# A change to a kernel

A Trainium2 kernel in raw Bass. Each change is traced through the code before it is run; then its result is given, and at the end why.

## The inputs

From the reference program:

~~~python
D_MODEL = 1024
BATCH = 1
SEQ = 512
DEPTH = 2
HEAD_DIM = 64
A_HEADS = 8
B_HEADS = 4
DILATED_CONFIGS = ((128, 1), (512, 4), (2048, 16))
MAX_WINDOW = 2048
Q_BLOCK = 128
A_WIDTH = A_HEADS * HEAD_DIM
B_QK_WIDTH = B_HEADS * 2 * HEAD_DIM
B_V_WIDTH = B_HEADS * 2 * HEAD_DIM
ATTN_IN = 3 * A_WIDTH + 2 * B_QK_WIDTH + B_V_WIDTH
ATTN_OUT = A_WIDTH + B_V_WIDTH
ATTN_SPLITS = (A_WIDTH, 2 * A_WIDTH, 3 * A_WIDTH, 3 * A_WIDTH + B_QK_WIDTH, 3 * A_WIDTH + 2 * B_QK_WIDTH)
LRU_WIDTH = D_MODEL
LRU_BLOCKS = 8
LRU_BLOCK_WIDTH = LRU_WIDTH // LRU_BLOCKS
LRU_C = 8.0
REC_CONV = 4
FFN_DIM = 3 * D_MODEL
FFN_CONV = 3
N_EVEN = (DEPTH + 1) // 2
N_ODD = DEPTH // 2
NORM_EPS = 1e-6
NEG_INF = -1e30
CHUNK = 64
A_HEADS_2 = 4
A_W = A_HEADS_2 * HEAD_DIM
A_LEFT_CHUNKS = 8
A_MAX_REL = 128
B_Q_LORA = 256
B_KV_LORA = 128
B_NOPE = 64
B_ROPE = 32
B_V = 64
ROPE_THETA = 10000.0
C_HEADS = 4
C_W = C_HEADS * HEAD_DIM
FORGET_BIAS_MEAN = 3.0
CONV_CH = 256
CONV_K = 31
N_BRANCH = 4
def setup_inputs(seed=0):
    out = dict(first_inputs(seed))
    for name, value in second_inputs(seed + 1).items():
        if name != "x":
            out[name + "_2"] = value
    return out
def setup_inputs(seed=0):
    import zlib
    import numpy as np
    out = dict(_drawn_inputs(seed))
    spreads = {}
    factors = {'a_q_norm': 8.0,
     'a_k_norm': 8.0,
     'b_q_norm': 3.624,
     'b_k_norm': 3.981,
     'b_sub_norm': 3.399,
     'b_lam_q1': 8.0,
     'rec_norm': 4.439,
     'rec_gate_a_b': 8.0,
     'rec_gate_x_b': 8.0,
     'ffn_conv_b': 4.51,
     'b_gate_2': 8.0,
     'rel_bias_2': 5.346,
     'g_q_lat_2': 8.0,
     'g_kv_lat_2': 8.0,
     'b_dw_2': 4.952,
     'g_conv_ln_2': 9.099,
     'b_conv_ln_2': 26.928,
     'b_forget_2': 34.472,
     'g_ffn_2': 2.755}
    for name, (base, spread) in spreads.items():
        noise = np.random.default_rng([zlib.crc32(name.encode()), seed]).standard_normal(out[name].shape)
        drawn = base * np.exp(spread * noise) if base else spread * noise
        out[name] = __import__('jax').numpy.asarray(drawn.astype(out[name].dtype))
    for name, factor in factors.items():
        out[name] = (out[name] * factor).astype(out[name].dtype)
    return out
~~~

## The kernel

This version passes the check below. Parts that the changes do not touch are left out, as marked.

~~~python
import math
from contextlib import ExitStack
import numpy as np
import concourse.bass as bass
from concourse import mybir
F32 = mybir.dt.float32
F32R = mybir.dt.float32r
I32 = mybir.dt.int32
ALU = mybir.AluOpType
ACT = mybir.ActivationFunctionType
P = 128
S = 512
# ... lines 13 to 15 left out
NRAW = 3
WIDE = 6
NETWORK = ((0, 8), (8, 16), (16, 24))
MIXED = (((0, 8), (8, 16), (16, 24), (24, 32)), ((0, 8), (8, 16), (16, 32)))
NPAIR = 3
# ... lines 21 to 27 stand in the diff
class Signal:
    def __init__(self, sem):
        self.sem, self.n, self.at = sem, 0, {}
    def tick(self, *events, by=1):
        self.n += by
        for event in events:
            self.at[event] = self.n
        return self.sem, by
class Blank:
    def then_inc(self, sem, by):
        pass
    def wait_ge(self, sem, value):
        pass
# ... lines 41 to 47 left out
    def wait_ge(self, signal, event=None):
        value = signal.n if event is None else signal.at[event] if self.counted else signal.at.get(event, 0)
        if self.seen.get(signal, 0) < value:
            self.seen[signal] = value
            self.on.wait_ge(signal.sem, value)
# ... lines 53 to 94 left out
def program(nc, x_in, small_in, fixed_in, heads_in, rel_in, pos_in, out):
    lay, nsmall = small_layout()
    ctx = ExitStack()
    with ctx:
# ... lines 99 to 112 left out
        hid = sb("hid", [P, 32, S], F32R)
# ... lines 114 to 120 left out
        tmp = sb("tmp", [P, 10, S])
        rp = sb("rp", [P, S])
        rt = sb("rt", [P, S])
# ... lines 124 to 129 left out
        banks = [ctx.enter_context(nc.psum_tensor(f"ps{i}", [P, S], F32)) for i in range(8)]
# ... lines 131 to 145 left out
        sp8, s1, s2, s3, s4 = (spb[:, i, :] for i in range(5))
# ... lines 147 to 158 left out
        product = signal("product")
# ... lines 160 to 162 left out
        high = signal("high")
# ... lines 164 to 167 left out
        low = signal("low")
        summed = signal("summed")
        inverse = signal("inverse")
        scaled = signal("scaled")
# ... lines 172 to 175 left out
        taps = signal("taps")
        vec = signal("vec")
# ... lines 178 to 208 left out
        def whole(w):
            kind, i = sources[w]
# ... lines 211 to 227 left out
        def put_group(key, name, layer, c0, k0):
# ... lines 229 to 245 left out
            freed[n21] = [(added, (key, "s3"))]
            freed[n22] = [(added, (key, "s1")), (w_low, place[key, "a22"])]
            freed[n12] = [(w_low, place[key, "a12"]), (added, (key, "s4"))]
        hid_flat = hid[:].rearrange("p a b -> p (a b)")
# ... lines 250 to 256 left out
            return hid_flat[:, at + 2048:at + 2816], hid_flat[:, at + 2816:at + 3584]
        def plain_hidden(k):
            return hi_lo(hid, k - 1 if k else 15)
        def network_banks(c):
# ... lines 261 to 266 stand in the diff
                steps += [("up", i, c) for c in range(c0 + (i > 0), c1)]
                if i + 1 < len(parts):
                    steps.append(("up", i + 1, c1))
                steps.append(("down", i, None))
            return steps
        extra = tmp[:, 0:2, :].rearrange("p a b -> p (a b)")[:, 0:768]
        def mat(name, layer, c0, kn=8, segs=None, lead=()):
            return [(name, (layer,) + lead, P * k, segs or [(c0, c0 + P)]) for k in range(kn)]
# ... lines 275 to 277 left out
        for c in range(8):
            y["first", c] = (hid[:, 8 * (c // 4) + c % 4, :], hid[:, 8 * (c // 4) + 4 + c % 4, :])
        for layer in range(2):
            for c, pair in enumerate([(hid[:, 0, :], hid[:, 2, :]), (hid[:, 1, :], hid[:, 3, :]), hi_lo(hid, 12),
# ... lines 282 to 284 left out
        def attention_steps(stage, units, beside, behind=None):
# ... lines 286 to 341 left out
        after = unit_steps(3)
# ... lines 343 to 345 left out
        for p, n, after in ((3, 3, unit_steps(4)), (4, 6, unit_steps(5)), (5, 10, vb_steps(0))):
# ... lines 347 to 354 left out
        after = unit_steps(7)
# ... lines 356 to 423 left out
        def tensor(T):
# ... lines 425 to 576 left out
            def qk(p, i, j):
                kind, half = pairs[p]
# ... lines 579 to 656 left out
            def group_of_products(key, name, layer, c0, k0, inner, places):
                if (key, "a11") not in place:
                    put_group(key, name, layer, c0, k0)
                kind, L = key[0], key[1]
                for m in PRODUCTS:
                    w, q = place[key, m], OPERAND[m]
                    T.wait_ge(w_low, w)
                    for p in range(2):
# ... lines 665 to 668 left out
                        elif m == "a12":
                            T.wait_ge(resid, (key, "a11", p))
                        elif m == "s3":
                            T.wait_ge(resid, (key, "s2", p))
                        elif m == "s4":
                            T.wait_ge(resid, (key, "s1", p))
                        else:
                            T.wait_ge(resid, (key, "s3", p))
                        for i in range(4):
                            c = inner + 2 * i
                            if q < 2:
                                T.wait_ge(low, ("hid_a", kind, L, c))
                            elif q < 4:
                                T.wait_ge(low, ("hid_b", kind, L, c + 1))
                            else:
                                T.wait_ge(low, ("hid_e", kind, L, c + 1))
# ... lines 685 to 693 left out
                        last.then_inc(*product.tick((key, m, p), *([("slab", w)] if p else [])))
# ... lines 695 to 707 left out
            def network(L, m):
                at_slab["ring"], at_slab["since"] = WIDE, len(raw_slot)
                at_slab["guard"] = [] if L else [(turned, ("first", 31, 0))]
                for what, part, c in in_turn(NETWORK):
                    if what == "up":
                        for half in range(2):
                            bank = (2 * c + half) % 6
# ... lines 715 to 721 stand in the diff
                        for g in range(2):
                            group_of_products(("down", L, part, g), "ffn_w_down", L, 512 * g, 8 * part, 8 * part,
                                              network_banks(8 * part + 8))
                    else:
                        for o in range(8):
                            bank = (0, 1, 2, 3)[o % 4]
                            linear(bank, ("down", L, 2, o), mat("ffn_w_down", L, P * o, 24)[16:24],
                                   [plain_hidden(k) for k in range(8)], lambda k: T.wait_ge(low, ("hid", L, 16 + k)))
                            free[bank] = (resid, ("down", L, 2, o))
                at_slab["ring"] = NRAW
            network(0, 1)
            def rec_x(c):
                bank = 2 * (c % 2) + 1
                linear(bank, ("rec_x", c), mat("rec_w_in", 0, 1024 + P * c), xr, x_chunk(2))
                free[bank] = (taps, ("rec", c))
# ... lines 737 to 740 left out
            def rec_1(c):
                pair = hi_lo(hid, 8 + c % 2)
                for bank, name, gate in ((4, "rec_a", "rec_gate_a_w"), (5, "rec_i", "rec_gate_x_w")):
                    linear(bank, (name, c), [(gate, (0, c), 0, [(0, P)])], [pair], lambda k: T.wait_ge(low, ("rec_x", c)))
                free[4], free[5] = (act, ("rec_a", c)), (vec, ("rec_g", c))
            def y_rec(k):
                if k < 6:
                    T.wait_ge(pool, ("rec_y", k))
                else:
                    T.wait_ge(low, ("rec_y", k))
# ... lines 751 to 772 left out
            def hybrid(L):
# ... lines 774 to 777 left out
                def plain(key, c0=0, segs=None):
# ... lines 779 to 784 left out
                def gated(n, c):
# ... lines 786 to 788 left out
                    linear(b2, ("proj", L, n, c), [("w_branch_2", (L, n), P * k, [(P * c, P * c + P)]) for k in range(2)],
                           [y[L, 2 * n], y[L, 2 * n + 1]], lambda k: T.wait_ge(low, ("y", L, 2 * n + k)))
# ... lines 791 to 795 left out
                for what, a in steps2:
# ... lines 797 to 801 left out
                    elif what == "latent_norms":
                        for which, lhs in enumerate((mean256, mean128)):
                            bk = next_bank(("latent_norm", L, which))
                            T.wait_ge(low, ("latent", L, which))
# ... lines 806 to 811 left out
                    elif what == "b_key":
# ... lines 813 to 816 left out
                        linear(bk, ("b_key", L, a), [("w_ukv_2", (L,), 0, [(128 * h, 128 * h + 64) for h in (2 * a, 2 * a + 1)])],
                               lat[2:3], lambda k: T.wait_ge(low, ("lat", L, 2)))
                        free[bk] = (vec, ("b_key", L, a))
                    elif what == "b_query":
                        q0 = 96 * a
                        bk = next_bank(("b_query", L, a))
                        linear(bk, ("b_query", L, a), [("w_uq_2", (L,), P * k, [(q0, q0 + 96), (q0 + 80, q0 + 96),
                                                                              (q0 + 64, q0 + 80)]) for k in range(2)],
                               lat[0:2], lambda k: T.wait_ge(low, ("lat", L, k)))
                        free[bk] = (vec, ("b_query", L, a))
                    elif what == "b_values":
# ... lines 828 to 834 left out
                        for half in range(2):
# ... lines 836 to 846 left out
                            t.then_inc(*product.tick(*done))
# ... lines 848 to 852 left out
                    elif what == "conv_mean":
                        T.wait_ge(low, ("conv_sum", L))
# ... lines 855 to 857 left out
                    elif what == "conv_var":
                        T.wait_ge(low, ("conv_square", L))
# ... lines 860 to 866 left out
                    elif what == "score":
                        u, c = a // NB, a // NB % 2
                        lanes = []
                        for k in range(2):
                            o = 64 * k
                            if u < 2:
                                if a % NB == 0:
                                    T.wait_ge(scaled, ("c_head", L, c))
                                    T.wait_ge(scaled, ("c_head", L, 2 + c))
# ... lines 876 to 884 left out
                            else:
                                p0 = 64 * k + 32 * c
                                if a % NB == 0:
                                    T.wait_ge(scaled, ("c_head", L, 4 + c))
                                    T.wait_ge(scaled, ("c_head", L, 6 + c))
# ... lines 890 to 907 left out
                for o in range(8):
                    bank = (0, 1, 2, 3)[o % 4]
                    linear(bank, ("w_o", L, o), mat("w_o_2", L, P * o), [(hid[:, k, :], hid[:, 16 + k, :]) for k in range(8)],
                           lambda k: T.wait_ge(low, ("merged", L, k)))
                    free[bank] = (resid, ("w_o", L, o))
                at_slab["ring"], at_slab["since"] = WIDE, len(raw_slot)
                at_slab["guard"] = [(turned, (L, 23, 0)), (turned, (L, 23, 1))]
                for what, part, c in in_turn(MIXED[L]):
                    c0, c1 = MIXED[L][part]
# ... lines 917 to 923 stand in the diff
                        for g in range(2):
                            group_of_products(("down2", L, part, g), "w_down_2", L, 512 * g, c0, c0, mixed_banks(c1))
                    else:
                        for o in range(8 - L):
                            bank = (0, 1, 2, 3)[o % 4]
                            linear(bank, ("down2", L, part, o), mat("w_down_2", L, P * o, 32)[c0:c1],
                                   [plain_hidden(k) for k in range(c1 - c0)],
                                   lambda k: T.wait_ge(low, ("hid2", L, c0 + k)))
                            free[bank] = (resid, ("down2", L, part, o))
# ... lines 933 to 935 left out
            def last_product(half, between):
# ... lines 937 to 939 left out
                for k in range(16):
# ... lines 941 to 949 left out
                    T.wait_ge(low, ("hid2", 1, 16 + k))
# ... lines 951 to 956 left out
                last.then_inc(*product.tick(group + (half,)))
# ... lines 958 to 989 left out
        def scalar(A):
            ac = A.on
            high_done = {"n": 0}
            def slab_high(n):
                kind, i = sources[n]
# ... lines 995 to 998 left out
                if n >= NPAIR:
                    A.wait_ge(product, ("slab", n - NPAIR))
# ... lines 1001 to 1070 left out
            def qk(p, i, j):
# ... lines 1072 to 1075 left out
                A.wait_ge(product, ("qk", p, i))
                if p:
                    A.wait_ge(summed, ("qk", p - 1, i))
                ac.activation(tmp[:, 4 + i, :], banks[pair_banks[p][i]][:], ACT.Square).then_inc(*squared.tick(("qk", p, i)))
# ... lines 1080 to 1082 left out
            def qk_turn(p):
                kind, half = pairs[p]
# ... lines 1085 to 1088 left out
            def values_out(group, event, bank0, dst):
                for b in (1, 3):
                    A.wait_ge(product, (group, "block", b))
# ... lines 1092 to 1107 left out
            for what, a in steps0:
# ... lines 1109 to 1114 left out
                elif what == "vb":
# ... lines 1116 to 1118 left out
                    if j:
                        A.wait_ge(product, ("vb", half, i))
# ... lines 1121 to 1126 left out
                elif what == "mix":
# ... lines 1128 to 1130 left out
                    else:
                        if a > 4:
                            A.wait_ge(mean, ("sub", a - 1))
                        ac.activation(tmp[:, 1, :], banks[4][:], ACT.Square).then_inc(*squared.tick(("sub", a)))
                elif what == "submean":
                    A.wait_ge(mean, ("sub", a))
                    if a > 4:
                        A.wait_ge(low, ("y", "first", a - 1))
# ... lines 1139 to 1147 left out
                if o:
                    square_chunk(1, o - 1)
            square_chunk(1, 7)
            def pair_high(kind, L, c, b):
                if c % 2 == 0:
# ... lines 1153 to 1161 stand in the diff
                    weights((key, f))
                    if f in between:
                        between[f]()
            def softplus():
                A.wait_ge(vec, "softplus_in")
                ac.activation(s2, s2, ACT.Exp, scale=-1.0).then_inc(*act.tick("softplus"))
            def network(L, m):
# ... lines 1169 to 1175 stand in the diff
                        A.wait_ge(vec, ("hid", L, c))
                        take_high(plain_hidden(c - 16)[0], g, ("hid", L, c))
                behind = None
                for what, part, c in in_turn(NETWORK):
                    if what == "up":
                        ahead = part > 0 and c == NETWORK[part][0]
                        for half in range(2):
                            ch, j = c + 24 * half, 2 * c + half
                            weights(("up", L, c, half))
                            if c == 0 and half == 0:
                                root(m)
# ... lines 1187 to 1198 stand in the diff
                                *act.tick(("up", L, c, half)))
                            if half == 0 and behind is not None:
                                if behind > 8:
                                    A.wait_ge(product, (("down", L, (behind - 1) // 8 - 1, 1), "a22", 1))
# ... lines 1203 to 1209 stand in the diff
                        if (L, c) == (0, 11):
                            softplus()
                        if (L, c) == (1, 13):
                            A.wait_ge(vec, "angles")
# ... lines 1214 to 1220 stand in the diff
                        for o in range(8):
                            weights(("down", L, 2, o))
                            if o:
                                square_chunk(m + 1, o - 1)
                        square_chunk(m + 1, 7)
            network(0, 1)
            def rec_gate(c):
                A.wait_ge(scaled, ("rec_g", c))
                ac.activation(att[:, c, :], banks[2 * (c % 2)][:], ACT.Gelu_apprx_tanh).then_inc(*act.tick(("rec_g", c)))
            def rec_in(c):
                A.wait_ge(scaled, ("rec_x", c))
                ac.activation(att[:, 8 + c, :], banks[2 * (c % 2) + 1][:], ACT.Identity, bias=col("rec_conv_b", c),
                              scale=col("rec_conv_w", 4 * c + 3)).then_inc(*act.tick(("rec_x", c)))
            def rec_high(c):
                A.wait_ge(taps, ("rec", c))
# ... lines 1236 to 1238 left out
            def rec_1(c):
                e = ring(c)[0]
                A.wait_ge(product, ("rec_a", c))
# ... lines 1242 to 1244 left out
                A.wait_ge(product, ("rec_i", c))
# ... lines 1246 to 1252 left out
            def rec_exp(c):
                e = ring(c)[0]
                A.wait_ge(act, ("rec_t", c))
                ac.activation(e, e, ACT.Exp, bias=s1[:, c:c + 1], scale=s1[:, c:c + 1]).then_inc(*act.tick(("rec_e", c)))
# ... lines 1257 to 1341 left out
            def hybrid(L):
# ... lines 1343 to 1355 left out
                for what, a in steps2:
# ... lines 1357 to 1359 left out
                    elif what == "latent":
                        weights(("latent", L, a))
                        A.wait_ge(scaled, ("latent", L, a))
                        ac.activation(att[:, 11 + a, :], att[:, 8 + a, :], ACT.Square).then_inc(*squared.tick(("latent", L, a)))
# ... lines 1364 to 1385 left out
                    elif what == "b_key":
                        weights(("b_key", L, a))
                        A.wait_ge(product, ("b_key", L, a))
                        copy(att[0:64, 13 + 2 * a, :], banks[bank_of["b_key", L, a]][64:128, :], ("b_key", L, a))
                    elif what == "b_values":
                        weights(("b_values", L))
                        A.wait_ge(product, ("b_values", L, 1))
                        copy(att[:, 21, :], banks[bank_of["b_values", L, 1]][:], ("b_values", L, 1))
                    elif what == "b_query":
                        weights(("b_query", L, a))
                        A.wait_ge(product, ("b_query", L, a))
                        copy(att[0:64, 8 + a, :], banks[bank_of["b_query", L, a]][0:64, :], ("b_query", L, a))
                    elif what == "d_input":
                        c, half = a
                        weights(("d", L, c, half))
                        if half:
                            A.wait_ge(scaled, ("d", L, c))
# ... lines 1403 to 1413 left out
                    elif what == "conv_square":
                        for c in range(2):
                            A.wait_ge(vec, ("centred", L, c))
                            ac.activation(tmp[:, 1 + c, :], dcon[:, c, :], ACT.Square).then_inc(*squared.tick(("conv", L, c)))
# ... lines 1418 to 1449 left out
                for c in range(8):
                    gated(3, c)
                    A.wait_ge(vec, ("gated_sum", L, 3, c))
                    take_high(hid[:, c, :], att[:, 8 + c, :], ("merged", L, c))
                m = 5 + 2 * L
                for o in range(8):
                    weights(("w_o", L, o))
                    if o:
                        square_chunk(m, o - 1)
# ... lines 1459 to 1465 stand in the diff
                        A.wait_ge(act, ("up2", L, c))
                        take_high(plain_hidden(c - plain)[0], b, ("hid2", L, c))
                behind = None
                for what, part, c in in_turn(MIXED[L]):
                    c0, c1 = MIXED[L][part]
                    if what == "up":
                        ahead = part > 0 and c == c0
                        weights(("up2", L, c))
                        if c == 0:
# ... lines 1475 to 1490 stand in the diff
                        behind = None
                    else:
                        for o in range(8):
                            weights(("down2", L, part, o))
# ... lines 1495 to 1500 left out
            for half in range(2):
# ... lines 1502 to 1504 left out
                ac.activation(tmp[:, 2, cols], hT[:, 7, cols], ACT.Square).then_inc(*squared.tick(("last", half)))
# ... lines 1506 to 1513 left out
        def vector(V):
# ... lines 1515 to 1517 left out
            def take_low(pair, src, event):
                V.wait_ge(high, event)
                ve.tensor_tensor(pair[1], src, pair[0].bitcast(F32), ALU.subtract).then_inc(*low.tick(event))
            def chunk(m, c):
                gname, g0 = gains[m]
                hi, lo = xr[c]
                if gname:
                    V.wait_ge(high, ("x", m, c))
                    ve.scalar_tensor_tensor(out=lo, in0=hT[:, c, :], scalar=col(gname, g0 + c), in1=hi.bitcast(F32),
                                            op0=ALU.mult, op1=ALU.subtract).then_inc(*low.tick(("x", m, c)))
# ... lines 1528 to 1544 left out
            def residuals(at, group, m, name=None):
                for o in range(8):
                    event = (name or group) + (o,)
                    V.wait_ge(product, group + (o,))
# ... lines 1549 to 1558 left out
            def slab_sums(upto):
                while sums_done["n"] < min(upto, len(sources)):
# ... lines 1561 to 1570 left out
                    if f in ("s2", "s4"):
                        V.wait_ge(added, (key, "s1" if f == "s2" else "s2"))
# ... lines 1573 to 1576 left out
            def pair_difference(kind, L, c, b):
                first, second = slice(0, 256), slice(256, 512)
                ve.tensor_tensor(b[:, second], b[:, first], b[:, second], ALU.subtract).then_inc(*vec.tick(("t1", kind, L, c)))
            def pair_sums(kind, L, c, b, other):
                first, second, t2 = slice(0, 256), slice(256, 512), extra[:, 0:256]
                ve.scalar_tensor_tensor(out=t2, in0=other[:, second], scalar=-1.0, in1=b[:, second], op0=ALU.mult,
                                        op1=ALU.subtract).then_inc(*vec.tick(("t2", kind, L, c)))
                V.wait_ge(vec, ("t2", kind, L, c))
                ve.scalar_tensor_tensor(out=extra[:, 256:512], in0=t2, scalar=-1.0, in1=other[:, first], op0=ALU.mult,
                                        op1=ALU.subtract).then_inc(*vec.tick(("t3", kind, L, c)))
                ve.scalar_tensor_tensor(out=extra[:, 512:768], in0=t2, scalar=-1.0, in1=b[:, first], op0=ALU.mult,
                                        op1=ALU.subtract).then_inc(*vec.tick(("t4", kind, L, c)))
# ... lines 1589 to 1596 left out
            def group_sums(key, places, between):
                first, second = slice(0, 256), slice(256, 512)
                g = key[3]
                def onto(o, cols, bank, op, *events):
                    V.wait_ge(resid, last_sum[o])
                    wide = cols == slice(0, S)
                    dst = hT[:, o, cols].rearrange("p (a b) -> p a b", b=256) if wide else hT[:, o, cols]
                    src = banks[bank][:, 0:256].unsqueeze(1).to_broadcast([P, 2, 256]) if wide else banks[bank][:, 0:256]
                    ve.tensor_tensor(dst, dst, src, op).then_inc(*resid.tick(*events))
                    last_sum[o] = events[0]
                for f in PRODUCTS:
                    for p in range(2):
                        o1, o2, bank = 4 * g + 2 * p, 4 * g + 2 * p + 1, places[2 * REGION[f] + p]
                        V.wait_ge(product, (key, f, p))
                        if f == "a11":
                            onto(o2, slice(0, S), bank, ALU.subtract, (key, "a11x", p))
                            onto(o1, second, bank, ALU.add, (key, "a11", p))
                        elif f == "s1":
                            onto(o2, second, bank, ALU.subtract, (key, f, p))
                        elif f == "s2":
                            onto(o1, second, bank, ALU.add, (key, f, p))
                        elif f == "a12":
                            onto(o1, first, bank, ALU.add, (key, f, p))
                        elif f == "s3":
                            onto(o2, second, bank, ALU.subtract, (key, f, p))
                        elif f == "s4":
                            onto(o1, second, bank, ALU.add, (key, f, p))
                        else:
                            onto(o2, first, bank, ALU.subtract, (key, f, p))
                    sums_for((key, f))
                    if f in between:
                        between[f]()
# ... lines 1629 to 1748 left out
            def qk_turn(p):
                kind, half = pairs[p]
# ... lines 1751 to 1821 left out
            def softplus():
# ... lines 1823 to 1826 left out
                ve.tensor_tensor(s2, apar, s1, ALU.max).then_inc(*vec.tick("softplus_in"))
# ... lines 1828 to 1837 left out
            def angles():
# ... lines 1839 to 1851 left out
                c1 = 6.28125
                c2 = float(np.float32(2 * math.pi - c1))
                c2 = float(np.frombuffer((np.frombuffer(np.float32(c2).tobytes(), np.uint32) & 0xFFFFF000).tobytes(), np.float32)[0])
                c3 = 2 * math.pi - c1 - c2
                for cc in (c1, c2, c3):
# ... lines 1857 to 1860 left out
                V.wait_ge(step)
                ve.tensor_scalar(ang, ang, -3.1415925, None, ALU.max).then_inc(*vec.tick("angles"))
            def network(L, m):
                wc = lay["ffn_conv_w"][0] + 144 * L
# ... lines 1865 to 1873 stand in the diff
                        take_low(plain_hidden(c - 16), g, ("hid", L, c))
                behind = None
                for what, part, c in in_turn(NETWORK):
                    if what == "up":
                        for half in range(2):
# ... lines 1879 to 1881 left out
                            scale(j % 6, ("up", L, c, half), m, ("up", L, c, half))
                            if half == 0 and behind is not None:
                                combine(behind)
                            b, ps = tmp[:, 4 + j % 6, :], banks[j % 6]
                            V.wait_ge(act, ("up", L, c, half))
# ... lines 1887 to 1890 left out
                            ve.scalar_tensor_tensor(
                                out=b[:, 2:S], in0=ps[:, 0:S - 2], scalar=small[:, wc + 3 * ch:wc + 3 * ch + 1],
                                in1=b[:, 2:S], op0=ALU.mult, op1=ALU.add).then_inc(*taps.tick(("up", L, c, half)))
                            if half == 0:
# ... lines 1895 to 1910 stand in the diff
                        if (L, c) == (0, 11):
                            softplus()
                        if (L, c) == (1, 11):
                            angles()
# ... lines 1915 to 1928 stand in the diff
                        residuals((0, 1, 2, 3) * 2, ("down", L, 2), m + 1)
            network(0, 1)
            def rec_taps(c):
                xc, ps = att[:, 8 + c, :], banks[2 * (c % 2) + 1]
# ... lines 1933 to 1937 left out
                ve.scalar_tensor_tensor(out=xc[:, 3:S], in0=ps[:, 0:S - 3], scalar=col("rec_conv_w", 4 * c),
                                        in1=xc[:, 3:S], op0=ALU.mult, op1=ALU.add).then_inc(*taps.tick(("rec", c)))
            def rec_low(c):
                if c >= 2:
                    V.wait_ge(product, ("rec_i", c - 2))
# ... lines 1943 to 1945 left out
            def rec_1(c):
                V.wait_ge(act, ("rec_i", c))
                V.wait_ge(taps, ("rec", c))
# ... lines 1949 to 2002 left out
            def hybrid(L):
                m = 4 + 2 * L
                def c_head(n):
                    V.wait_ge(product, ("c_head", L, n))
                    V.wait_ge(inverse, ("root", m))
                    ve.scalar_tensor_tensor(out=att[:, n, :], in0=banks[bank_of["c_head", L, n]][:],
                                            scalar=-0.125 if n % 4 < 2 else 1.0, in1=rt[:], op0=ALU.mult,
                                            op1=ALU.mult).then_inc(*scaled.tick(("c_head", L, n)))
# ... lines 2011 to 2017 left out
                def gated(n, c):
# ... lines 2019 to 2021 left out
                    V.wait_ge(product, ("proj", L, n, c))
# ... lines 2023 to 2035 left out
                for what, a in steps2:
# ... lines 2037 to 2100 left out
                    elif what == "conv_sum":
                        V.wait_ge(taps, ("conv", L, 0, 30))
# ... lines 2103 to 2153 left out
                    elif what == "tap":
                        c, n = a
                        w = col("w_dw", 62 * L + 31 * c + 30 - n)
                        if n == 0:
                            V.wait_ge(vec, ("u", L, c))
                            V.wait_ge(product, ("b_values", L, 1))
                            ve.tensor_scalar(dcon[:, c, :], uu[:, c, :], w, col("b_dw", 2 * L + c), ALU.mult, ALU.add).then_inc(
                                *taps.tick(("conv", L, c, 0)))
                        elif c == 0:
                            V.wait_ge(taps, ("conv", L, 0, n - 1))
                            ve.scalar_tensor_tensor(out=dcon[:, 0, n:S], in0=uu[:, 0, 0:S - n], scalar=w, in1=dcon[:, 0, n:S],
                                                    op0=ALU.mult, op1=ALU.add).then_inc(*taps.tick(("conv", L, 0, n)))
# ... lines 2166 to 2187 left out
                for c in range(8):
                    gated(3, c)
                    take_low((hid[:, c, :], hid[:, 16 + c, :]), att[:, 8 + c, :], ("merged", L, c))
                m = 5 + 2 * L
                residuals((0, 1, 2, 3) * 2, ("w_o", L), m)
                plain = MIXED[L][-1][0]
# ... lines 2194 to 2202 stand in the diff
                        V.wait_ge(act, ("up2", L, c))
                        take_low(plain_hidden(c - plain), b, ("hid2", L, c))
                behind = None
                for what, part, c in in_turn(MIXED[L]):
                    c0, c1 = MIXED[L][part]
# ... lines 2208 to 2236 stand in the diff
                        residuals((0, 1, 2, 3) * 2, ("down2", L, part), m + 1)
                    else:
                        last_residuals()
            for L in range(2):
                hybrid(L)
            for half in range(2):
                cols = slice(256 * half, 256 * half + 256)
                V.wait_ge(product, ("down2", 1, 2, 7, half))
# ... lines 2245 to 2261 left out
        def gpsimd(G):
# ... lines 2263 to 2282 left out
            def rec_4(c):
                q = tmp[:, 4 + c % 4, :]
                G.wait_ge(high, ("rec_y", c))
                gp.tensor_tensor(hid[:, 8 + c, :], q, hid[:, c, :].bitcast(F32), ALU.subtract).then_inc(
# ... lines 2287 to 2460 left out
        for engine in (tensor, scalar, vector, gpsimd, sync):
# ... lines 2462 to 2532 left out
~~~

## The check

Each version is built for the chip and then run in the instruction-level simulator with its race detector on. The run must end, and the outputs must be finite and agree with the reference within bounds. A version can fail by a data race, a semaphore race, a deadlock, NaN or inf, wrong values, a read of memory that it has not written, or a refusal by the build. The simulator fills memory that was never written with NaN and refuses most reads of bytes that still belong to an earlier tile.

## Change 1, to the kernel above

~~~diff
--- before.py
+++ after.py
@@ -21,7 +21,7 @@
 LAG = 2
 EPS = 1e-6
 BIG = 1e30
-PRODUCTS = ("a11", "s1", "a12", "s2", "s4", "s3", "a22")
+PRODUCTS = ("a11", "s1", "s2", "a12", "s3", "s4", "a22")
 REGION = {"a11": 0, "s1": 1, "s2": 2, "a12": 0, "s3": 2, "s4": 1, "a22": 2}
 OPERAND = {"a11": 0, "s1": 1, "a12": 2, "s4": 3, "s2": 4, "s3": 5, "a22": 6}
 LOG1P = [2.0 / (2 * i + 1) for i in range(9)]
@@ -261,6 +261,10 @@
             return [(2 * c + i) % 6 for i in (2, 3, 4, 5, 0, 1)]
         def mixed_banks(c):
             return [(c + i) % 6 for i in (1, 2, 3, 4, 0, 5)]
+        def network_chunk(c):
+            return tmp[:, 4 + 2 * c % 6, :] if c <= 16 and c % 2 == 0 else banks[2 * c % 6][:]
+        def mixed_chunk(L, c):
+            return tmp[:, 4 + c % 6, :] if c <= MIXED[L][-1][0] and c % 2 == 0 else banks[c % 6][:]
         def in_turn(parts):
             steps = []
             for i, (c0, c1) in enumerate(parts):
@@ -715,7 +719,14 @@
                             first = c == 0 and half == 0
                             linear(bank, ("up", L, c, half), mat("ffn_w_up", L, P * (c + 24 * half)), xr, x_chunk(m),
                                    between=square_sum if first and m == 1 else None)
-                            free[bank] = (taps, ("up", L, c, half))
+                            if half:
+                                free[bank] = (taps, ("up", L, c, half))
+                            elif c > 16:
+                                free[bank] = (low, ("hid", L, c))
+                            elif c % 2:
+                                free[bank] = (low, ("hid_b", "down", L, c))
+                            else:
+                                free[bank] = (vec, ("hid", L, c))
                             if first and m != 1:
                                 root(m)
                     elif part < 2:
@@ -917,7 +928,13 @@
                     if what == "up":
                         bank = c % 6
                         linear(bank, ("up2", L, c), mat("w_up_2", L, P * c), xr, x_chunk(5 + 2 * L))
-                        free[bank] = (scaled, ("up2", L, c))
+                        plain = MIXED[L][-1][0]
+                        if c > plain:
+                            free[bank] = (low, ("hid2", L, c))
+                        elif c % 2:
+                            free[bank] = (low, ("hid_b", "down2", L, c))
+                        else:
+                            free[bank] = (act, ("up2", L, c))
                         if c == 0:
                             root(5 + 2 * L)
                     elif c1 < 32:
@@ -1153,9 +1170,8 @@
                     A.wait_ge(vec, ("t1", kind, L, c))
                     take_high(hidden(c, "a")[0], b, ("hid_a", kind, L, c))
                 else:
-                    A.wait_ge(vec, ("t2", kind, L, c))
+                    A.wait_ge(vec, ("t4", kind, L, c))
                     take_high(hidden(c, "b")[0], b, ("hid_b", kind, L, c))
-                    A.wait_ge(vec, ("t4", kind, L, c))
                     take_high(hidden(c, "e")[0], extra, ("hid_e", kind, L, c))
             def group_weights(key, between):
                 for f in PRODUCTS:
@@ -1169,7 +1185,7 @@
                 bc = lay["ffn_conv_b"][0] + 48 * L
                 wc = lay["ffn_conv_w"][0] + 144 * L
                 def split(c):
-                    g = tmp[:, 4 + 2 * c % 6, :]
+                    g = network_chunk(c)
                     if c < 16:
                         pair_high("down", L, c, g)
                     else:
@@ -1187,12 +1203,12 @@
                             if ahead and half:
                                 weights((("down", L, part - 1, 0), "a11"))
                             A.wait_ge(scaled, ("up", L, c, half))
-                            if c >= 19:
-                                A.wait_ge(low, ("hid", L, c - 3))
-                            elif c >= 3 and c % 2:
+                            if c == 19:
+                                A.wait_ge(low, ("hid", L, 16))
+                            elif c >= 3 and c % 2 and c < 19:
                                 A.wait_ge(vec, ("t3", "down", L, c - 2))
                             elif c >= 3:
-                                A.wait_ge(low, ("hid_b", "down", L, c - 3))
+                                A.wait_ge(vec, ("hid", L, c - 3))
                             ac.activation(tmp[:, 4 + j % 6, :], banks[j % 6][:], ACT.Identity,
                                           bias=small[:, bc + ch:bc + ch + 1],
                                           scale=small[:, wc + 3 * ch + 2:wc + 3 * ch + 3]).then_inc(
@@ -1203,7 +1219,7 @@
                                 split(behind)
                         g = tmp[:, 4 + 2 * c % 6, :]
                         A.wait_ge(taps, ("up", L, c, 0))
-                        ac.activation(g, g, ACT.Gelu_apprx_tanh).then_inc(*act.tick(("gelu", L, c)))
+                        ac.activation(banks[2 * c % 6][:], g, ACT.Gelu_apprx_tanh).then_inc(*act.tick(("gelu", L, c)))
                         behind = c
                         if c == 23:
                             split(23)
@@ -1214,7 +1230,7 @@
                             ac.activation(rp[64:128, :], tmp[64:128, 2, :], ACT.Sin).then_inc(*act.tick("rope"))
                     elif part < 2:
                         c = 8 * part + 8
-                        group_weights(("down", L, part, 0), {"a12": lambda: split(c)})
+                        group_weights(("down", L, part, 0), {"s2": lambda: split(c)})
                         group_weights(("down", L, part, 1), {})
                         behind = None
                     else:
@@ -1459,7 +1475,7 @@
                 square_chunk(m, 7)
                 plain = MIXED[L][-1][0]
                 def split2(c):
-                    b = tmp[:, 4 + c % 6, :]
+                    b = mixed_chunk(L, c)
                     if c < plain:
                         pair_high("down2", L, c, b)
                     else:
@@ -1475,16 +1491,18 @@
                             root(m)
                         if ahead:
                             weights((("down2", L, part - 1, 0), "a11"))
-                        b = tmp[:, 4 + c % 6, :]
                         A.wait_ge(scaled, ("up2", L, c))
-                        ac.activation(b, b, ACT.Square).then_inc(*act.tick(("up2", L, c)))
+                        if c >= 6 and c % 2 == 0 and c <= plain:
+                            A.wait_ge(vec, ("t3", "down2", L, c - 5))
+                        ac.activation(mixed_chunk(L, c), banks[c % 6][:], ACT.Square).then_inc(*act.tick(("up2", L, c)))
+                        if part and c == c0 + 2:
+                            A.wait_ge(product, (("down2", L, part - 1, 1), "a22", 1))
                         if behind is not None:
-                            if behind > 8:
-                                A.wait_ge(product, (("down2", L, min((behind - 1) // 8, plain // 8) - 1, 1), "a22", 1))
                             split2(behind)
                         behind = c
-                        if c == 31:
-                            split2(31)
+                        if c == 31 or (c == c1 - 1 and c1 < 32):
+                            split2(c)
+                            behind = None
                     elif c1 < 32:
                         group_weights(("down2", L, part, 0), {"s1": lambda: split2(c1)})
                         group_weights(("down2", L, part, 1), {})
@@ -1865,9 +1883,9 @@
                 def combine(c):
                     if c < 16 and c % 2:
                         V.wait_ge(vec, ("hid", L, c))
-                        pair_sums("down", L, c, tmp[:, 4 + 2 * c % 6, :], tmp[:, 4 + 2 * (c - 1) % 6, :])
+                        pair_sums("down", L, c, network_chunk(c), network_chunk(c - 1))
                 def split(c):
-                    g = tmp[:, 4 + 2 * c % 6, :]
+                    g = network_chunk(c)
                     if c < 16:
                         pair_low("down", L, c, g)
                     else:
@@ -1895,16 +1913,16 @@
                                 if behind is not None:
                                     split(behind)
                                 sums_for(("up", L, c, 0), 3)
-                        g, v = tmp[:, 4 + 2 * c % 6, :], tmp[:, 4 + (2 * c + 1) % 6, :]
+                        g, v = banks[2 * c % 6][:], tmp[:, 4 + (2 * c + 1) % 6, :]
                         behind = c
                         if c in (8, 16):
                             continue
                         V.wait_ge(act, ("gelu", L, c))
                         V.wait_ge(taps, ("up", L, c, 1))
-                        ve.tensor_tensor(g, g, v, ALU.mult).then_inc(*vec.tick(("hid", L, c)))
+                        ve.tensor_tensor(network_chunk(c), g, v, ALU.mult).then_inc(*vec.tick(("hid", L, c)))
                         if c < 16 and c % 2 == 0:
                             V.wait_ge(vec, ("hid", L, c))
-                            pair_difference("down", L, c, g)
+                            pair_difference("down", L, c, network_chunk(c))
                         if c == 23:
                             split(23)
                         sums_for(("up", L, c, 1), 4)
@@ -1915,14 +1933,14 @@
                     elif part < 2:
                         c = 8 * part + 8
                         def finish():
-                            g, v = tmp[:, 4 + 2 * c % 6, :], tmp[:, 4 + (2 * c + 1) % 6, :]
+                            g, v = network_chunk(c), tmp[:, 4 + (2 * c + 1) % 6, :]
                             V.wait_ge(act, ("gelu", L, c))
                             V.wait_ge(taps, ("up", L, c, 1))
-                            ve.tensor_tensor(g, g, v, ALU.mult).then_inc(*vec.tick(("hid", L, c)))
+                            ve.tensor_tensor(g, banks[2 * c % 6][:], v, ALU.mult).then_inc(*vec.tick(("hid", L, c)))
                             if c < 16:
                                 V.wait_ge(vec, ("hid", L, c))
-                                pair_difference("down", L, c, g)
-                        group_sums(("down", L, part, 0), network_banks(c), {"a11": finish, "a12": lambda: split(c)})
+                                pair_difference("down", L, c, network_chunk(c))
+                        group_sums(("down", L, part, 0), network_banks(c), {"a11": finish, "s2": lambda: split(c)})
                         group_sums(("down", L, part, 1), network_banks(c), {})
                         behind = None
                     else:
@@ -2194,9 +2212,9 @@
                 def combine2(c):
                     if c < plain and c % 2:
                         V.wait_ge(act, ("up2", L, c))
-                        pair_sums("down2", L, c, tmp[:, 4 + c % 6, :], tmp[:, 4 + (c - 1) % 6, :])
+                        pair_sums("down2", L, c, mixed_chunk(L, c), mixed_chunk(L, c - 1))
                 def split2(c):
-                    b = tmp[:, 4 + c % 6, :]
+                    b = mixed_chunk(L, c)
                     if c < plain:
                         pair_low("down2", L, c, b)
                     else:
@@ -2208,29 +2226,30 @@
                     if what == "up":
                         if c == 0:
                             root(m)
-                        b = tmp[:, 4 + c % 6, :]
                         V.wait_ge(product, ("up2", L, c))
                         V.wait_ge(inverse, ("root", m))
-                        if c >= plain + 6:
-                            V.wait_ge(low, ("hid2", L, c - 6))
-                        elif c >= 6:
-                            V.wait_ge(low, ("hid_e", "down2", L, (c - 6) | 1))
-                        ve.scalar_tensor_tensor(out=b, in0=banks[c % 6][:], scalar=0.0, in1=rt[:], op0=ALU.max,
+                        ve.scalar_tensor_tensor(out=banks[c % 6][:], in0=banks[c % 6][:], scalar=0.0, in1=rt[:], op0=ALU.max,
                                                 op1=ALU.mult).then_inc(*scaled.tick(("up2", L, c)))
                         if behind is not None:
                             combine2(behind)
-                        if c < plain and c % 2 == 0:
+                        if c < plain and c % 2 == 0 and not (part and c == c0):
                             V.wait_ge(act, ("up2", L, c))
-                            pair_difference("down2", L, c, b)
+                            pair_difference("down2", L, c, mixed_chunk(L, c))
                         if behind is not None:
                             split2(behind)
                         behind = c
-                        if c == 31:
-                            split2(31)
+                        if c == 31 or (c == c1 - 1 and c1 < 32):
+                            combine2(c)
+                            split2(c)
+                            behind = None
                         if not (part and c == c0):
                             sums_for(("up2", L, c), 4)
                     elif c1 < 32:
-                        group_sums(("down2", L, part, 0), mixed_banks(c1), {"a12": lambda: split2(c1)})
+                        def finish2():
+                            if c1 < plain:
+                                V.wait_ge(act, ("up2", L, c1))
+                                pair_difference("down2", L, c1, mixed_chunk(L, c1))
+                        group_sums(("down2", L, part, 0), mixed_banks(c1), {"a11": finish2, "s2": lambda: split2(c1)})
                         group_sums(("down2", L, part, 1), mixed_banks(c1), {})
                         behind = None
                     elif L == 0:
~~~

### Trace

1. Hunks in order.
- `PRODUCTS`: s2 now precedes a12, s3 precedes s4; `REGION` stays.
- New `network_chunk(c)` and `mixed_chunk(L, c)`: a `tmp` slot for even c up to 16 (or `plain`), otherwise a PSUM bank.
- Tensor `network` and `hybrid`: `free[bank]` moves to `low`, `vec` or `act` events.
- Scalar `pair_high`: one wait on t4 before both `take_high` calls.
- Scalar `network`: `split` reads `network_chunk`; waits before the Identity change; Gelu writes `banks[2 * c % 6]`; the hook moves to "s2".
- Scalar `hybrid`: Square reads `banks[c % 6]` and writes `mixed_chunk`; new t3 wait; the a22 wait moves to `c == c0 + 2`; the last chunk of a part is split at once.
- Vector `network`: the multiply reads the bank and writes `network_chunk`; hook on "s2".
- Vector `hybrid`: relu and scale in place in PSUM; `low` waits removed; `finish2`; hooks on "a11" and "s2".

2. Product order. The `resid` waits printed in `group_of_products` are a12 on resid a11, s3 on resid s2, s4 on resid s1, a22 on resid s3. In the new order regions run 0, 1, 2, 0, 2, 1, 2, and each awaited sum precedes its waiter in `group_sums`. Do the groups use the bank that holds the early chunk? `network_banks(8)` is [0, 1, 2, 3, 4, 5]; chunk 8 sits in banks 16 % 6 = 4 and 5, region 2, first used by s2, now third. The waits for a11, s1 and s2 stand in lines 665 to 668, left out. `free[4]` is (vec, ("hid", L, 8)), ticked in `finish` on the "a11" hook, ahead of s2, so no cycle shows. `mixed_banks(8)` is [3, 4, 5, 0, 2, 1]: bank 2 of chunk 8 is in region 2, freed by (act, ("up2", L, 8)).

3. Operand legality. The Trainium skill, PSUM — Partial Sum Buffer, allows a VectorE instruction one PSUM tensor input and 4-byte writes. The multiply has `g` in PSUM and `v` in `tmp`; `pair_sums` has `b` (odd c, bank) and `other` (even c, `tmp`); `pair_difference` sees only even c below 16 or `plain`, so `tmp`; `take_low` subtracts an SBUF `pair[0]`. All banks are F32. Each instruction keeps to one PSUM input.

4. Gelu into the gate bank. ScalarE writes `banks[2 * c % 6]` after `A.wait_ge(taps, ("up", L, c, 0))`, the last VectorE tap on that bank. The multiply waits on `act` ("gelu"). For c = 1 the product lands in bank 2; `combine(1)` waits `vec` ("hid"), and ScalarE's `take_high` now waits t4, the last of the three `pair_sums` reads, which keeps the two engines off one bank together. `free[2]` is (low, hid_b), the last reader if `pair_low` (lines 1589 to 1596, left out) reads `b` there.

5. `tmp` slots in `network`. Identity of (c, half) writes slot (2c + half) % 6, last used by chunk c − 3.
- c = 3: slot 0 held chunk 0, read as `other` by `pair_sums(1)`; t3 of c − 2 = 1 is its last read of `other`. `take_low` of chunk 0 precedes that on VectorE. Slot 1 was `v` of chunk 0, read by the earlier multiply.
- c = 4: slot 2 was only the Gelu input of chunk 1, slot 3 is `v`; ("hid", L, 1) covers both.
- c = 11: t3 of 9, after `finish` of chunk 8.
- c = 19: chunk 16 in slot 32 % 6 = 2, and 38 % 6 = 2; closed by (low, ("hid", L, 16)).
- c = 20 to 23: ("hid", L, c − 3) covers `v`; the products live in banks.
The multiply for even c overwrites the slot that Gelu read and waits on that Gelu.

6. `tmp` slots in `hybrid`. Square for even c writes slot c % 6, last held by c − 6, whose last `other` read is t3 of c − 5. With L = 0, `plain` = 24: c = 6 waits t3 of 1; c = 8 waits t3 of 3; c = 24 waits t3 of 19. With L = 1, `plain` = 16: c = 16 waits t3 of 11. Every c − 5 is odd and below `plain`, so each event exists. Odd c and c > `plain` square in place in the bank after `scaled`, and `free` names the `low` event of the final read. The removed `low` waits guarded `tmp` writes by VectorE that no longer occur; the in-place relu follows `product`.

7. The moved a22 wait. `in_turn` for L = 0 gives up 0..7, up 8, down 0, up 9..15, up 16, down 1. ScalarE: c = 7 splits 6, then 7, `behind` = None. c = 8 sets `behind` = 8; the "s1" hook splits it. c = 9 has `behind` None. c = 10 = c0 + 2 waits a22 of (part 0, g = 1), then splits 9, overwriting part 0's hidden storage. The old condition `behind > 8` fired first at the same c = 10. At c = 18 the wait names part 1 before `split2(17)`; at c = 26 part 2 before `split2(25)`. Chunk 8 is written without that wait in both versions, on the unchanged "s1" hook; `hidden` is left out, so its slot is not confirmed.

8. Does the "s1" hook on ScalarE deadlock, now that t1 of chunk 8 comes later? ScalarE `split2(8)` waits t1, ticked by `finish2` after VectorE's a11 sums. Those need product a11 for p = 0 and 1, which needs the a11 slab, issued no later than the `ahead` step, and low hid_a of 0, 2, 4, 6, all done by VectorE at c = 7. ScalarE has issued the s1 weights before it blocks. VectorE then runs `sums_for((key, "a11"))` before the hook; those sums may depend on slab loads that `freed` releases, and the body is left out. The printed `freed` entries name `added` and `w_low`, with n12 needing a12's `w_low` and the s4 sum, and `slab_sums` orders s2 after s1 and s4 after s2, which the new order still respects. VectorE's `split2(8)` on "s2" waits `high` hid_a, ticked on ScalarE's earlier "s1" hook. In `network`, both hooks sit on "s2" and `finish` on "a11", so the chain is acyclic.

9. `extra` reuse at the end of a part. VectorE at c = 7: `combine2(6)` does nothing, `split2(6)`, then `combine2(7)` waits `act` ("up2", 7) and rewrites `extra`, whose ScalarE reader for chunk 5 finished through `take_low` waiting on `high` at c = 6. ScalarE at c = 7 issues Square, splits 6 (t1 from c = 6), then waits t4 of 7, which VectorE reaches after `high` hid_a of 6. At c = 31, `combine2(31)` is empty since 31 ≥ `plain`. For the plain part, c1 = 32, so only the `c == 31` clause takes the split.

10. Accumulation bits. ScalarE and VectorE writes to banks leave the written-bits alone; the next `linear` starts a new group over them, with flags in lines left out and unchanged by the diff.

11. Weighing. No printed line gives a certain fault. Remaining doubts, in order: a cycle through the weight ring under the new product order (step 8, bodies left out), then a bank reuse by the down groups whose waits are in lines 665 to 668. The riskiest new access is the shared read of an odd chunk's bank by VectorE and ScalarE, closed by `A.wait_ge(vec, ("t4", kind, L, c))` and by `free[bank] = (low, ("hid_b", ...))`. The version is expected to pass.

Verdict before the run: it passes the check (chance of passing: 66 in 100).

### Result

The version passed the check.

## Why change 1 passed

A near version failed with a data race:

~~~text
PsumBankConflict: PSUM bank conflict (core 0): Activation READ(ps2) and the earlier DVE READ(ps2) both use PSUM bank 2, partitions 0-31, and nothing orders them: the earlier instruction is DVE instruction #441 and engine Activation is only synchronized with DVE instructions through #439.
[cut]
~~~

From that version to this one:

~~~diff
--- before.py
+++ after.py
@@ -1171,7 +1171,6 @@
                     take_high(hidden(c, "a")[0], b, ("hid_a", kind, L, c))
                 else:
-                    A.wait_ge(vec, ("t2", kind, L, c))
+                    A.wait_ge(vec, ("t4", kind, L, c))
                     take_high(hidden(c, "b")[0], b, ("hid_b", kind, L, c))
-                    A.wait_ge(vec, ("t4", kind, L, c))
                     take_high(hidden(c, "e")[0], extra, ("hid_e", kind, L, c))
             def group_weights(key, between):
~~~

The change moves odd hidden chunks into PSUM: `network_chunk(1)` is `banks[2]`. For such a chunk `pair_sums` issues VectorE instructions ticked t2, t3 and t4, of which t2 and t4 read `b`, and ScalarE reads the same `b` in `take_high(hidden(c, "b")[0], b, ...)`. The deciding rule is in the Trainium skill, PSUM — Partial Sum Buffer: two engines on one bank and quadrant at once collide, read against read included, and may read wrong data. `A.wait_ge(vec, ("t4", kind, L, c))` ahead of both `take_high` calls holds ScalarE until the last `pair_sums` read of the bank completes.

The near version kept the old order: wait t2, read `b`, wait t4. Those lines were safe in the original kernel, where `b` was a `tmp` slot in SBUF and two unordered reads do no harm. Its message shows an Activation read and a DVE read of `ps2`, with ScalarE synchronized through #439 and the unordered instruction at #441. That gap of two fits t2 as #439 and t4 as #441. The two versions differ only in these waits, and t4 is the only `pair_sums` read of the bank after t2, so the pair is t4 against the hid_b `take_high`; the message does not name the chunk, and c = 1 of the first `network` is the first odd chunk in bank 2. The simulator pass settles nothing about the chip.

The trace in hindsight. Step 4 decided it, naming the t4 wait that keeps both engines off one bank; step 11 ranked that access riskiest. Step 4 is false in "the last of the three `pair_sums` reads": two of the three, t2 and t4, read `b` in the bank, while t3 reads `t2` and `other`; t4 is still the last. Step 5 is false in "The multiply for even c overwrites the slot that Gelu read" for c = 18, 20 and 22, where `network_chunk(c)` is the bank; it holds for even c up to 16. Steps 2, 4, 7, 8, 9 and 10 rested on left-out lines: the first-product waits, `pair_low`, `hidden`, `sums_for` and the matmul flags. The pass settles, for the simulator, both doubts of step 11: no cycle through the weight ring and no unordered bank reuse by the down groups.

To carry over. When a change moves a buffer that ScalarE and VectorE both read from SBUF into a PSUM bank, check that each read by one engine is ordered with every read by the other in the same bank and quadrant, since two engines reading there at once collide.
